# A change to a kernel

A Trainium2 kernel in Tile for eight cores. Each change is traced through the code before it is run; then its result is given, and at the end why.

## The inputs

From the reference program:

~~~python
D_MODEL = 1024
BATCH = 1
SEQ = 512
DEPTH = 2
CTX_LEN = 256
GRID_W = 64
HG_WIDTH = D_MODEL // 2
HG_DIM = 128
HG_HEADS = HG_WIDTH // HG_DIM
CHUNK = 64
DA_WIDTH = D_MODEL // 4
DA_HEADS = 4
DA_V = DA_WIDTH // DA_HEADS
DA_QK = DA_V // 2
DA_QK_WIDTH = DA_HEADS * 2 * DA_QK
Q_BLOCK = 128
ROPE_THETA = 10000.0
ROPE_AXIS_DIM = DA_QK // 2
FT_WIDTH = D_MODEL // 4
FT_GROUPS = 4
MIX_WIDTH = HG_WIDTH + DA_WIDTH + FT_WIDTH
IN_SPLITS = (HG_WIDTH, HG_WIDTH, HG_WIDTH, HG_WIDTH, HG_WIDTH, DA_QK_WIDTH, DA_QK_WIDTH, DA_WIDTH, FT_WIDTH)
IN_WIDTH = sum(IN_SPLITS)
FF_HIDDEN = ((8 * D_MODEL // 3 + 255) // 256) * 256
N_MOD = 6
EPS = 1e-6
kernel_name = "hymba_style_hgrn2_diffattn_fnet_dit"
_drawn_inputs = setup_float32
def setup_float32(seed: int = 0) -> dict:
    key = jax.random.key(0)
    ks = jax.random.split(key, 15)
    f32 = jnp.float32
    nrm = lambda k, s: jax.random.normal(k, s, f32)
    return {
        "x": nrm(ks[0], (BATCH, SEQ, D_MODEL)),
        "c": nrm(ks[1], (BATCH, D_MODEL)),
        "ctx": nrm(ks[2], (BATCH, CTX_LEN, D_MODEL)),
        "c_ctx": nrm(ks[3], (D_MODEL,)),
        "w_mod": nrm(ks[4], (DEPTH, D_MODEL, N_MOD * D_MODEL)) * (0.5 * D_MODEL ** -0.5),
        "b_mod": nrm(ks[5], (DEPTH, N_MOD * D_MODEL)) * 0.01,
        "norm_g": 1.0 + 0.02 * nrm(ks[6], (DEPTH, 4, D_MODEL)),
        "w_in": nrm(ks[7], (DEPTH, D_MODEL, IN_WIDTH)) * D_MODEL ** -0.5,
        "w_out": nrm(ks[8], (DEPTH, MIX_WIDTH, D_MODEL)) * MIX_WIDTH ** -0.5,
        "hg_lb_logits": 0.1 * nrm(ks[9], (2, DEPTH, HG_WIDTH)),
        "hg_onorm": 1.0 + 0.02 * nrm(ks[10], (DEPTH, HG_DIM)),
        "da_lambda": 0.1 * nrm(ks[11], (DEPTH, 4, DA_QK)),
        "da_subln": 1.0 + 0.02 * nrm(ks[12], (DEPTH, DA_V)),
        "w_ffn_in": nrm(ks[13], (DEPTH, D_MODEL, 2 * FF_HIDDEN)) * D_MODEL ** -0.5,
        "w_ffn_out": nrm(ks[14], (DEPTH, FF_HIDDEN, D_MODEL)) * FF_HIDDEN ** -0.5,
    }
def setup_float32(seed=0):
    import zlib
    import numpy as np
    out = dict(_drawn_inputs(seed))
    spreads = {}
    factors = {'norm_g': 3.05, 'hg_lb_logits': 8.0, 'hg_onorm': 8.0, 'da_subln': 8.0}
    for name, (base, spread) in spreads.items():
        noise = np.random.default_rng([zlib.crc32(name.encode()), seed]).standard_normal(out[name].shape)
        drawn = base * np.exp(spread * noise) if base else spread * noise
        out[name] = __import__('jax').numpy.asarray(drawn.astype(out[name].dtype))
    for name, factor in factors.items():
        out[name] = (out[name] * factor).astype(out[name].dtype)
    return out
def setup_inputs():
    return {k: jnp.asarray(v).astype(jnp.bfloat16) for k, v in setup_float32(0).items()}
~~~

## The kernel

This version passes the check below. Parts that the changes do not touch are left out, as marked.

~~~python
import math
import numpy as np
import ml_dtypes
import concourse.bass as bass
import concourse.tile as tile
from concourse import mybir
A = mybir.AluOpType
AF = mybir.ActivationFunctionType
AX = mybir.AxisListType
BF = mybir.dt.bfloat16
F32 = mybir.dt.float32
U8 = mybir.dt.uint8
RG = [list(range(8))]
D = 1024
EPS = 1e-6
NT = 96
LAT = 64
def input_shard_spec():
    tok = ("core_a", "core_b", "hbm")
    return {"x": (None, tok, None), "ctx": (None, tok, None)}
def _bf(a):
    return np.ascontiguousarray(np.asarray(a, dtype=np.float64).astype(np.float32)).astype(ml_dtypes.bfloat16)
# ... lines 23 to 33 left out
    j96 = np.zeros((96, 96))
# ... lines 35 to 68 left out
        for R in range(8):
# ... lines 70 to 83 left out
def kernel(tc: tile.TileContext, ins: dict, outs: list) -> None:
    nc = tc.nc
    ACT, DVE, POOL, PE, SP = nc.scalar, nc.vector, nc.gpsimd, nc.tensor, nc.sync
# ... lines 87 to 90 left out
    with tc.sbuf_pool(name="sb", bufs=1) as sb, tc.psum_pool(name="ps", bufs=1) as ps:
        def bank(shape, dt, name, tag="db"):
            return ps.tile(shape, dt, name=name, tag=tag, bufs=2)
        def dep(inst, on):
            tc.add_manual_dep(
                inst.ins, on.ins.name,
                mybir.DependencyInfo(mybir.DependencyClass.Sync, mybir.DependencyReason.DATA), reason="pace",
            )
        def after(inst, on):
            tc.add_manual_dep(
                inst.ins, on.ins.name,
                mybir.DependencyInfo(mybir.DependencyClass.NoSync, mybir.DependencyReason.DATA), reason="order",
            )
        flight = []
        def bulk(out, in_, gate=None, window=900000):
# ... lines 106 to 116 left out
            return d
        def exchange(items, stream=None):
            with tc.collective(
                replica_groups=RG, shared_outs=[o for o, _, _, _ in items], sems=len(items), stream=stream
            ) as cc:
                incs = []
                for (o, i, kind, pat), sem in zip(items, cc.sems):
                    incs.append(cc.remote_dma_broadcast_einops(o, i, remote_sem=sem, **{kind: pat}))
                for (o, i, kind, pat), sem, inc in zip(items, cc.sems, incs):
                    cc.wait_inc(sem, inc, acquire=[o])
        def wide(shape, dt, name):
            return ps.tile(shape, dt, name=name, tag="w", bufs=2)
        def sbt(shape, dt, name, tag=None, bufs=None):
            return sb.tile(shape, dt, name=name, tag=tag or name, bufs=bufs)
# ... lines 131 to 138 left out
        def load_mod(l, off, n, name, gate=None):
            w = sbt([128, 8, n], BF, "wm" + name, tag={256: "hTc", 512: "wfo1", 768: "wm1"}[n])
            b = sbt([1, n], BF, "bm" + name)
            bulk(b[:], bm[l : l + 1, bass.ds(pid * n + off, n)], gate)
            v = wm[l].rearrange("(p k) n -> p k n", p=128)
            s = 4 if n == 256 else 2
            for h in range(0, 8, s):
                bulk(w[:, h : h + s, :], v[:, h : h + s, bass.ds(pid * n + off, n)], gate)
            return w, b
# ... lines 148 to 159 left out
        ident = ij[:, 0:128]
        j96 = ij[0:96, 128:224]
        win, wout, wfi, wfo = ins["w_in"], ins["w_out"], ins["w_ffn_in"], ins["w_ffn_out"]
        def load_u(l, gate=None):
            t = sbt([128, 8, 256], BF, f"wu{l}", tag="wu")
            for h in range(2):
                k4 = slice(4 * h, 4 * h + 4)
                bulk(t[:, k4, :], win[l].rearrange("(k p) n -> p k n", p=128)[:, k4, 3328:3584], gate)
            return t
        def load_g(l, gate=None, t=None):
            if t is None:
                t = sbt([128, 8, 512], BF, f"wg{l}", tag="wg")
            v = win[l].rearrange("(k p) n -> p k n", p=128)
            for h in range(4):
                bulk(t[:, 2 * h : 2 * h + 2, :], v[:, 2 * h : 2 * h + 2, 1024:1536], gate)
            return t
        def load_in(l, gate=None):
            v = win[l].rearrange("(k p) n -> p k n", p=128)
            wq = sbt([128, 8, 128], BF, f"wq{l}", tag="wq")
            bulk(wq[:, :, 0:32], v[:, :, bass.ds(pid * 32 + 2560, 32)], gate)
            bulk(wq[:, :, 64:96], v[:, :, bass.ds(pid * 32 + 2816, 32)], gate)
            wn = sbt([128, 8, 448], BF, f"wn{l}", tag="wn")
            for h in range(2):
                k4 = slice(4 * h, 4 * h + 4)
                bulk(wn[:, k4, 0:128], v[:, k4, bass.ds(hh * 128, 128)], gate)
            for h in range(2):
                k4 = slice(4 * h, 4 * h + 4)
                bulk(wn[:, k4, 128:256], v[:, k4, bass.ds(dr * 512 + hh * 128 + 1536, 128)], gate)
            for h in range(2):
                k4 = slice(4 * h, 4 * h + 4)
                bulk(wn[:, k4, 256:384], v[:, k4, bass.ds(hh * 128 + 512, 128)], gate)
            bulk(wn[:, :, 384:448], v[:, :, bass.ds(hh * 64 + 3072, 64)], gate)
            return wn, wq
        def rotate(wq, gate=None):
            for b in (0, 64):
                src = wq[:, :, b : b + 32].rearrange("p k (a h i) -> p k a h i", a=2, h=2)
                dst = wq[:, :, b + 32 : b + 64].rearrange("p k (a h i) -> p k a h i", a=2, h=2)
                for ax in range(2):
                    i = POOL.tensor_scalar(
                        out=dst[:, :, ax, 0, :], in0=src[:, :, ax, 1, :], scalar1=-1.0, scalar2=None, op0=A.mult
                    )
                    if gate is not None:
                        after(i, gate)
                    i = POOL.tensor_copy(dst[:, :, ax, 1, :], src[:, :, ax, 0, :])
                    if gate is not None:
                        after(i, gate)
        def load_wout(l, gate=None):
            t = sbt([128, 8, D], BF, f"wo{l}", tag="wo")
            v = wout[l].rearrange("(k p) n -> p k n", p=128)
            for h in range(8):
                bulk(t[:, h : h + 1, :], v[:, h : h + 1, :], gate)
            return t
        def load_ffi(l, gate=None):
            t = sbt([128, 8, 704], BF, f"wfi{l}", tag="wfi")
            v = wfi[l].rearrange("(k p) n -> p k n", p=128)
            for h in range(4):
                bulk(t[:, 2 * h : 2 * h + 2, 0:352], v[:, 2 * h : 2 * h + 2, bass.ds(pid * 352, 352)], gate)
                bulk(t[:, 2 * h : 2 * h + 2, 352:704], v[:, 2 * h : 2 * h + 2, bass.ds(pid * 352 + 2816, 352)], gate)
            return t
        def load_ffo(l, js, gate=None):
            v = wfo[l].rearrange("(r q) n -> q r n", r=8)
            ts = []
            for j in js:
                n = 128 if j < 2 else 96
                t = sbt([128, 8, D], BF, f"wfo{l}_{j}", tag=f"wfo{j}" if j < 2 else "wo")
                for h in range(8):
                    bulk(t[0:n, h : h + 1, :], v[128 * j : 128 * j + n, h : h + 1, :], gate)
                ts.append(t)
            return ts
        wu0 = load_u(0)
        bd = sbt([128, 256], BF, "bd")
        bulk(bd[:], cst["bd"][:, :])
        in0 = load_in(0)
        nh = sbt([128, 16], F32, "nh")
        POOL.memset(nh[:], -0.5)
        ones1 = sbt([1, 2], BF, "ones1")
        POOL.memset(ones1[:], 1.0)
        cnum = sbt([128, 2], BF, "cnum")
        POOL.memset(cnum[:, 0:1], 1.0 / D)
        POOL.memset(cnum[:, 1:2], 1.0 / 128)
        th = sbt([128, 2, 8], F32, "cth")
        ACT.activation(th[:], cv[:], AF.Tanh, scale=0.5)
        sc2 = sbt([128, 2, 8], F32, "sc2")
        DVE.scalar_tensor_tensor(out=sc2[:], in0=th[:], scalar=1.0, in1=cv[:], op0=A.add, op1=A.mult)
        sct = sbt([128, 8, 2], BF, "sct")
        DVE.tensor_scalar(
            out=sct[:].rearrange("p k c -> p c k"), in0=sc2[:], scalar1=0.5, scalar2=None, op0=A.mult
        )
        def modulation(wb, nb, name, behind=None):
            w, b = wb
            p = bank([128, nb, 2], F32, "modp")
            for o in range(nb):
                for k in range(8):
                    i = PE.matmul(p[:, o, :], w[:, k, 128 * o : 128 * o + 128], sct[:, k, :], start=(k == 0), stop=False)
                    if behind is not None:
                        after(i, behind)
                PE.matmul(p[:, o, :], b[:, 128 * o : 128 * o + 128], ones1[:], start=False, stop=True)
            mine = sbt([128, nb, 2], F32, "mm" + name)
            DVE.tensor_copy(mine[:], p[:])
            every = sbt([128, 8, nb, 2], F32, "mod" + name)
            exchange([(every[:], mine[:], "repeat", "R p b c -> S p R b c")], "mod")
            return every[:].rearrange("p r b c -> p (r b) c")
        mod0a = modulation(wm0a, 2, "0a")
        idf = sbt([NT, NT], F32, "idf")
        DVE.tensor_copy(idf[:], ident[0:NT, 0:NT])
        xr = sbt([128, 8, NT], F32, "xr")
        xp = bank([128, 8, NT], BF, "xp")
        for k in range(8):
            PE.transpose(xp[:, k, :], xb[:, 128 * k : 128 * k + 128], ident[0:NT, 0:NT])
        DVE.tensor_copy(xr[:], xp[:])
        gp_ = bank([128, 64], BF, "gTp")
        PE.transpose(gp_[:], ng[:], ident[0:64, 0:64])
        gT = sbt([128, 2, 4, 8], F32, "gT")
        DVE.tensor_copy(gT[:].rearrange("p l g k -> p (l g k)"), gp_[:])
        junk = sbt([128, 8, NT], BF, "junkt", tag="junk2")
        def rstd_of(ssq, n, w, dim, eps, name):
            t = sbt([n, w], F32, name + "_t")
            if dim == 1:
                DVE.tensor_scalar(out=t[:], in0=ssq, scalar1=eps, scalar2=None, op0=A.add)
            else:
                POOL.tensor_scalar(out=t[:], in0=ssq, scalar1=1.0 / dim, scalar2=eps, op0=A.mult, op1=A.add)
            r = sbt([n, w], F32, name + "_r")
            POOL.tensor_tensor(out=r[:], in0=t[:], in1=nh[0:n, 0:w], op=A.pow)
            return r
        def spread(r, n, w, name):
            p = bank([128, w, n], F32, "rb" + name)
            for h in range(w):
                PE.matmul(p[:, h, :], r[:, h : h + 1].to_broadcast([n, 128]), idf[0:n, 0:n], start=True, stop=True)
            return p
        def inv_rms(src, n, eps, name):
            sq = sbt([128, 8, NT], BF, "sq" + name, tag="sq", bufs=2)
            ACT.activation(sq[:, :, 0:n], src, AF.Square)
            p = bank([NT, 1], F32, "ss" + name)
            for k in range(8):
                PE.matmul(p[0:n, :], sq[:, k, 0:n], cnum[:, 0:1], start=(k == 0), stop=(k == 7))
            return spread(rstd_of(p[0:n, :], n, 1, 1, eps, "rs" + name), n, 1, name)
        def pieces(n):
            r = [(0, 4, 0, LAT), (4, 8, 0, LAT)]
            return r if n == LAT else r + [(0, 8, LAT, NT - LAT)]
        def vec(v, lo, w, k=8):
            c = 0 if lo == 0 else 1
            return v[:, :, c : c + 1].to_broadcast([128, k, w])
        def row(p, lo, w, k=8):
            return p[:, 0:1, lo : lo + w].to_broadcast([128, k, w])
        def spans(n):
            return ((0, LAT, DVE),) if n == LAT else ((0, LAT, DVE), (LAT, NT - LAT, DVE))
        def scale_of(mod, so, l, gi, name):
            t = sbt([128, 8, 2], F32, name)
            DVE.scalar_tensor_tensor(
                out=t[:], in0=mod[:, 8 * so : 8 * so + 8, :], scalar=1.0,
                in1=gT[:, l, gi, :].unsqueeze(2).to_broadcast([128, 8, 2]), op0=A.add, op1=A.mult,
            )
            return t
        def gate_of(mod, so, l, gi, name):
            t = sbt([128, 8, 2], F32, name)
            DVE.tensor_tensor(
                out=t[:], in0=mod[:, 8 * so : 8 * so + 8, :],
                in1=gT[:, l, gi, :].unsqueeze(2).to_broadcast([128, 8, 2]), op=A.mult,
            )
            return t
        def make_hT(n, a_v, b_v, name, rb=None):
            if rb is None:
                rb = inv_rms(xr[:, :, 0:n], n, EPS, "n" + name)
            xa = sbt([128, 8, NT], F32, "xa" + name, tag="xa")
            for lo, w, E in spans(n):
                E.tensor_tensor(
                    out=xa[:, :, lo : lo + w], in0=xr[:, :, lo : lo + w], in1=vec(a_v, lo, w), op=A.mult
                )
            hT = sbt([128, 8, n], BF, "hT" + name, tag="hTown")
            for k0, k1, lo, w in pieces(n):
                v = xa[:, k0:k1, lo : lo + w]
                DVE.tensor_tensor(out=v, in0=v, in1=row(rb, lo, w, k1 - k0), op=A.mult)
                DVE.tensor_tensor(
                    out=hT[:, k0:k1, lo : lo + w], in0=v, in1=vec(b_v[:, k0:k1, :], lo, w, k1 - k0), op=A.add
                )
            return hT
        def gather_hT(hT, n, name):
            tl = sbt([128, 8, 8, LAT], BF, f"hTl{name}", tag="hTl")
            t2 = None
            items = [(tl[:, k : k + 4], hT[:, k : k + 4, 0:LAT], "repeat", "R p k f -> S p k R f") for k in (0, 4)]
            if n > LAT:
                t2 = sbt([128, 8, 8, NT - LAT], BF, f"hTc{name}", tag="hTc")
                items.append((t2[:], hT[:, :, LAT:NT], "repeat", "R p k f -> S p k R f"))
            exchange(items, "hT")
            return tl, t2
        qr = sbt([128, 768], BF, "qr")
        kr = sbt([128, 768], BF, "kr")
        POOL.memset(qr[:], 0.0)
        POOL.memset(kr[:], 0.0)
        def mixer(l, hT, wu, wg, wins, last, early, hook, tail):
            n = LAT if last else NT
            wn, wq = wins
            parts = gather_hT(hT, NT, f"m{l}")
            lat = parts[0][:].rearrange("p k r t -> p k (r t)")
            ctx = parts[1][:].rearrange("p k r t -> p k (r t)")
            up = bank([128, 2, NT], F32, "up")
            for ct in range(2):
                for k in range(8):
                    PE.matmul(
                        up[:, ct, :], wu[:, k, 128 * ct : 128 * ct + 128], hT[:, k, :], start=(k == 0), stop=(k == 7)
                    )
            uT = sbt([128, 2, NT], BF, f"uT{l}", tag="uT")
# ... lines 362 to 402 left out
            def natural(tiles):
                for i in tiles:
                    p = bank([128, 448], F32, "natp")
                    for k in range(8):
                        lhs = lat[:, k, 128 * i : 128 * i + 128] if i < 4 else ctx[:, k, 128 * i - 512 : 128 * i - 384]
                        after(PE.matmul(p[:], lhs, wn[:, k, :], start=(k == 0), stop=(k == 7)), qlast)
                    done = ACT.copy(nat[:, i, :], p[:, 0:384])
                    DVE.tensor_copy(va[:, i, 0:64], p[:, 384:448])
                return done
# ... lines 412 to 418 left out
            Q = sbt([128, 768], BF, f"Q{l}", tag="Q")
            qth = sbt([128, 768], BF, f"qth{l}", tag="qth")
            vn = sbt([128, 6, 128], BF, f"vn{l}", tag="vn")
            tot2 = sbt([128, 384], F32, f"tot{l}_1", tag="tot1")
            def flips(p, col, tiles, vals=False):
                for i in tiles:
                    j = 3 - i if i < 4 else 9 - i
# ... lines 426 to 508 left out
            def da_step():
                if da:
                    da.pop(0)()
# ... lines 512 to 556 left out
            P = sbt([128, 6, 128], BF, f"P{l}", tag="P")
# ... lines 558 to 604 left out
            AC = sbt([128, 2, 512], BF, f"AC{l}", tag="AC")
# ... lines 606 to 622 left out
            for c in range(8):
                t, h = c // 2, 64 * (c % 2)
                jobs.append((0, 0, c, P[:, t, h : h + 64], t))
                if t % 2:
                    jobs.append((1, 0, c, A128[:, t // 2, h : h + 64], t - 1))
                if t >= 2:
                    for i in range(2):
                        jobs.append((2, 0, c, A256[:, i, 64 * c - 256 : 64 * c - 192], i))
                for i in range(2):
                    jobs.append((3 + (c >= 4), 0, c, AC[:, i, 64 * c : 64 * c + 64], 4 + i))
                if not last:
                    t = 4 + c // 4
                    h = 32 * (c % 4)
                    jobs.append((0, 1, c, P[:, t, h : h + 32], t))
                    if t == 5:
                        jobs.append((1, 1, c, A128[:, 2, h : h + 32], 4))
            jobs.sort(key=lambda j: j[0])
            for i, (_, part, c, lhs, t) in enumerate(jobs):
                same = [x for x, j in enumerate(jobs) if j[1] == part and j[2] // 4 == c // 4]
                o = op[0:LAT, c, :] if part == 0 else op[LAT:NT, c, :]
                pv = PE.matmul(o, lhs, vn[:, t, :], start=(i == same[0]), stop=(i == same[-1]))
            snd = sbt([NT, 8, 128], BF, f"snd{l}", tag="snd")
            for a in (0, 4):
# ... lines 646 to 650 left out
                DVE.copy_predicated(
                    snd[0:n, a : a + 4, :], dirm[0:n, 0:1].unsqueeze(1).to_broadcast([n, 4, 128]), mirror
                )
            orc = sbt([NT, 8, 128], BF, f"orc{l}", tag="orc")
            exchange([(orc[0:n], snd[0:n], "rearrange", "R p S f -> S p R f")], "hg")
            while da:
                da_step()
            tail(pv, dlast)
            gp = bank([128, 4, NT], F32, "gp")
            for h in range(4):
                for k in range(8):
                    PE.matmul(
                        gp[:, h, 0:n], wg[:, k, 128 * h : 128 * h + 128], hT[:, k, 0:n], start=(k == 0), stop=(k == 7)
                    )
            gth = sbt([128, 4, NT], BF, f"gth{l}", tag="gth")
            ACT.activation(gth[:, :, 0:n], gp[:, :, 0:n], AF.Tanh, scale=0.5)
            gg = sbt([128, 4, NT], F32, f"gg{l}", tag="gg")
            DVE.scalar_tensor_tensor(
                out=gg[:, :, 0:n], in0=gth[:, :, 0:n], scalar=1.0, in1=gp[:, :, 0:n], op0=A.add, op1=A.mult
            )
            DVE.tensor_scalar(
                out=gg[:, :, 0:n], in0=gg[:, :, 0:n], scalar1=ohb[:, l : l + 1], scalar2=None, op0=A.mult
            )
            mT = sbt([128, 8, NT], BF, f"mT{l}", tag="mT")
            yp = bank([128, 2, NT], F32, "yp")
            for t in range(2):
                for R in range(8):
                    for c in range(2):
                        PE.matmul(
                            yp[:, t, 0:n], aball[:, R, t, 128 * c : 128 * c + 128], ftc[:, R, c, 0:n],
                            start=(R == 0 and c == 0), stop=(R == 7 and c == 1),
                        )
            ACT.copy(mT[:, 6:8, 0:n], yp[:, :, 0:n])
            mix = sbt([NT, 256], BF, f"mix{l}", tag="mix")
            dT = bank([NT, 8, 68], BF, "dT")
            for R in range(8):
                PE.transpose(dT[0:n, R, 0:65], drc[:, R, 0:n], ident[0:65, 0:65])
            rl = sbt([NT, 8], F32, f"rl{l}", tag="rl")
            DVE.reciprocal(rl[0:n], dT[0:n, :, 64])
            rv = rl[0:n].rearrange("p (h m) -> p h m", m=2)[:, :, 1]
            DVE.tensor_scalar(out=rv, in0=rv, scalar1=nlam[0:n, l : l + 1], scalar2=None, op0=A.mult)
            o2 = sbt([NT, 4, 2, 64], F32, f"o2{l}", tag="o2")
            DVE.tensor_tensor(
                out=o2[0:n].rearrange("p h m d -> p (h m) d"), in0=dT[0:n, :, 0:64],
                in1=rl[0:n].unsqueeze(2).to_broadcast([n, 8, 64]), op=A.mult,
            )
            od = sbt([NT, 4, 64], F32, f"od{l}", tag="od")
            DVE.tensor_tensor(out=od[0:n], in0=o2[0:n, :, 0, :], in1=o2[0:n, :, 1, :], op=A.add)
            osq = sbt([NT, 4, 64], F32, f"osq{l}", tag="osq")
            DVE.tensor_tensor(out=osq[0:n], in0=od[0:n], in1=od[0:n], op=A.mult)
            dss = sbt([NT, 4], F32, f"dss{l}", tag="dss")
            DVE.tensor_reduce(out=dss[0:n], in_=osq[0:n], axis=AX.X, op=A.add)
            drs = rstd_of(dss[0:n], n, 4, 64, EPS, f"drs{l}")
            DVE.tensor_tensor(out=od[0:n], in0=od[0:n], in1=drs[:].unsqueeze(2).to_broadcast([n, 4, 64]), op=A.mult)
            DVE.tensor_tensor(
                out=mix[0:n, :].rearrange("p (h d) -> p h d", h=4), in0=od[0:n],
                in1=slb[0:n, l : l + 1, :].to_broadcast([n, 4, 64]), op=A.mult,
            )
            mp = bank([128, 2, n], BF, "mixp")
            for k in range(2):
                PE.transpose(mp[:, k, :], mix[0:n, 128 * k : 128 * k + 128], ident[0:n, 0:n])
            ACT.copy(mT[:, 4:6, 0:n], mp[:])
            ohp = bank([128, 4, NT], F32, "ohp")
            for h in range(4):
                PE.matmul(ohp[:, h, 0:n], orc[0:n, 2 * h, :], ident[0:n, 0:n], start=True, stop=False)
                PE.matmul(ohp[:, h, 0:n], orc[0:n, 2 * h + 1, :], j96[0:n, 0:n], start=False, stop=True)
            hsq = sbt([128, 4, NT], BF, f"hsq{l}", tag="hsq")
            ACT.activation(hsq[:, :, 0:n], ohp[:, :, 0:n], AF.Square)
            og = sbt([128, 4, NT], F32, f"og{l}", tag="og")
            DVE.tensor_tensor(out=og[:, :, 0:n], in0=ohp[:, :, 0:n], in1=gg[:, :, 0:n], op=A.mult)
            hs = bank([NT, 4], F32, "hs")
            for h in range(4):
                PE.matmul(hs[0:n, h : h + 1], hsq[:, h, 0:n], cnum[:, 1:2], start=True, stop=True)
            hb = spread(rstd_of(hs[0:n, :], n, 4, 1, EPS, f"hrs{l}"), n, 4, f"h{l}")
            DVE.tensor_tensor(out=mT[:, 0:4, 0:n], in0=og[:, :, 0:n], in1=hb[:], op=A.mult)
            return mT
        def residual(yp, n, g_v, eps, name, out=None):
            y = yp[:, :, 0:n]
            rb = inv_rms(y, n, eps, "y" + name)
            t = sbt([128, 8, NT], F32, "yt" + name, tag="ytmp")
            for lo, w, E in spans(n):
                E.tensor_tensor(out=t[:, :, lo : lo + w], in0=yp[:, :, lo : lo + w], in1=vec(g_v, lo, w), op=A.mult)
            for lo, w, E in spans(n):
                v = t[:, :, lo : lo + w]
                E.tensor_tensor(out=v, in0=v, in1=row(rb, lo, w), op=A.mult)
                o = (xr if out is None else out)[:, :, lo : lo + w]
                E.tensor_tensor(out=o, in0=xr[:, :, lo : lo + w], in1=v, op=A.add)
        def ffn(l, hT, n, wi, wo, cb=None):
            parts = gather_hT(hT, n, f"f{l}")
            hid = sbt([128, 3, 8, n], BF, f"hid{l}", tag="hid")
            for j in range(3):
                rj = 128 if j < 2 else 96
                gu = []
                for b, nm in ((0, "fg"), (352, "fu")):
                    p = wide([128, 768], F32, nm)
                    for lo, hi, o in ((0, LAT, 0),) if n == LAT else ((0, LAT, 0), (LAT, NT, 512)):
                        w = 8 * (hi - lo)
                        for k in range(8):
                            t = parts[0] if lo == 0 else parts[1]
                            mm = PE.matmul(
                                p[0:rj, o : o + w], wi[:, k, b + 128 * j : b + 128 * j + rj],
                                t[:, k].rearrange("p r t -> p (r t)"),
                                start=(k == 0), stop=(k == 7),
                            )
                    gu.append(p)
                    if cb is not None:
                        cb(mm)
                        cb = None
                W = 8 * n
                ft = sbt([128, 768], BF, f"ft{l}{j}", tag="ft", bufs=2)
                fs = sbt([128, 768], BF, f"fs{l}{j}", tag="fs", bufs=2)
                for lo, w, t0 in ((0, 512, 0),) if n == LAT else ((0, 512, 0), (512, 256, LAT)):
                    ACT.activation(ft[0:rj, lo : lo + w], gu[0][0:rj, lo : lo + w], AF.Tanh, scale=0.5)
                    DVE.scalar_tensor_tensor(
                        out=fs[0:rj, lo : lo + w], in0=ft[0:rj, lo : lo + w], scalar=1.0, in1=gu[0][0:rj, lo : lo + w],
                        op0=A.add, op1=A.mult,
                    )
                    DVE.tensor_tensor(
                        out=hid[0:rj, j, :, t0 : t0 + w // 8],
                        in0=fs[0:rj, lo : lo + w].rearrange("p (r t) -> p r t", r=8),
                        in1=gu[1][0:rj, lo : lo + w].rearrange("p (r t) -> p r t", r=8), op=A.mult,
                    )
            POOL.memset(hid[96:128, 2], 0.0)
            rec = sbt([128, 8, 3, n], BF, f"hrec{l}", tag="hrec")
            exchange([(rec[:], hid[:], "rearrange", "R p j S t -> S p R j t")])
            yp = wide([128, 8, 128], F32, "ffy")
            cnt = 0
            for j in range(3):
                rj = 128 if j < 2 else 96
                for R in range(8):
                    for b in range(8):
                        PE.matmul(
                            yp[:, b, 0:n], wo[j][0:rj, R, 128 * b : 128 * b + 128], rec[0:rj, R, j, :],
                            start=(cnt == 0 and b % 4 == 0), stop=(cnt == 23 and b % 4 == 3),
                        )
                    cnt += 1
            return yp
        def outproj(mT, n, w):
            yp = wide([128, 8, 128], F32, "opy")
            ks = [6, 7, 4, 5, 0, 1, 2, 3]
            for k in ks:
                for b in range(8):
                    PE.matmul(
                        yp[:, b, 0:n], w[:, k, 128 * b : 128 * b + 128], mT[:, k, 0:n],
                        start=(k == ks[0] and b % 4 == 0), stop=(k == ks[-1] and b % 4 == 3),
                    )
            return yp
        ssx = sbt([NT, 1], F32, "ssx")
        ACT.activation(junk[0:NT].rearrange("p a b -> p (a b)")[:, 0:512], xb[:, 0:512], AF.Square, accum_out=ssx[:])
        ssx2 = sbt([NT, 1], F32, "ssx2")
        ACT.activation(junk[0:NT].rearrange("p a b -> p (a b)")[:, 0:512], xb[:, 512:1024], AF.Square, accum_out=ssx2[:])
        DVE.tensor_tensor(out=ssx[:], in0=ssx[:], in1=ssx2[:], op=A.add)
        rb0 = spread(rstd_of(ssx[:], NT, 1, D, EPS, "rsx"), NT, 1, "x")
        xn = sbt([128, 8, NT], F32, "xn", tag="xa")
        for lo, w, E in spans(NT):
            E.tensor_tensor(out=xn[:, :, lo : lo + w], in0=xr[:, :, lo : lo + w], in1=row(rb0, lo, w), op=A.mult)
        a1 = scale_of(mod0a, 1, 0, 0, "a1_0")
        hT = sbt([128, 8, NT], BF, "hTm0", tag="hTown")
        for k0, k1, lo, w in pieces(NT):
            E = DVE if lo == 0 else POOL
            v = xn[:, k0:k1, lo : lo + w]
            E.tensor_tensor(out=v, in0=v, in1=vec(a1[:, k0:k1, :], lo, w, k1 - k0), op=A.mult)
            hlast = E.tensor_tensor(
                out=hT[:, k0:k1, lo : lo + w], in0=v, in1=vec(mod0a[:, k0:k1, :], lo, w, k1 - k0), op=A.add
            )
        rotate(in0[1], hlast)
        ldf = sbt([128, 1], F32, "ldf")
        DVE.tensor_tensor(out=ldf[:], in0=lbl[:, 1:2], in1=lbl[:, 0:1], op=A.subtract)
# ... lines 819 to 824 left out
        DVE.tensor_scalar(out=fco[:, 1, 0:1], in0=ldt[:], scalar1=-0.25, scalar2=0.25, op0=A.mult, op1=A.add)
        DVE.tensor_scalar(out=fco[:, 1, 1:2], in0=ldt[:], scalar1=0.25, scalar2=0.75, op0=A.mult, op1=A.add)
        DVE.tensor_scalar(out=fco[:, 1, 2:3], in0=fco[:, 1, 0:1], scalar1=-0.5, scalar2=None, op0=A.mult)
        DVE.tensor_scalar(out=fco[:, 1, 3:4], in0=fco[:, 1, 0:1], scalar1=0.5, scalar2=None, op0=A.mult)
# ... lines 829 to 836 left out
        ftc = sbt([96, 8, 2, 96], BF, "ftc")
        wg0 = sbt([128, 8, 512], BF, "wg0", tag="wg")
        nlam = sbt([NT, 2], F32, "nlam")
        ohb = sbt([128, 2], F32, "ohb")
        def early0(g):
            bulk(rope[:], cst["rope"][:, :], g)
            bulk(flip[:], cst["flip"][bass.ds(pid, 1)].rearrange("o p f -> p (o f)"), g)
# ... lines 844 to 850 left out
            bulk(ftc[:].rearrange("p a b c -> p (a b c)"), cst["ft"][bass.ds(pid, 1)].rearrange("o p f -> p (o f)"), g)
        st = {}
        def hook0(gate):
            st["wm0b"] = load_mod(0, 2048, 512, "0b", gate)
            st["wo"] = load_wout(0, gate)
            st["wfi"] = load_ffi(0, gate)
            st["wm1"] = load_mod(1, 0, 768, "1", gate)
            st["wfo"] = load_ffo(0, (0,), gate)
        def tail0(pe, dv):
            m = st["m"] = modulation(st["wm0b"], 4, "0b", pe)
            st["g1"] = gate_of(m, 0, 0, 1, "g1_0")
            st["a2"] = scale_of(m, 2, 0, 2, "a2_0")
            st["g2"] = gate_of(m, 3, 0, 3, "g2_0")
            m1 = st["m1"] = modulation(st["wm1"], 6, "1", pe)
            st["a1_1"] = scale_of(m1, 1, 1, 0, "a1_1")
            st["g1_1"] = gate_of(m1, 2, 1, 1, "g1_1")
            st["a2_1"] = scale_of(m1, 4, 1, 2, "a2_1")
            st["g2_1"] = gate_of(m1, 5, 1, 3, "g2_1")
            st["wfo"] += load_ffo(0, (1,))
            lpr = sbt([NT, 2, 2, 32], F32, "lpr")
            lv = dlb[:].rearrange("p l (a b d) -> p l a b d", a=2, b=2)
            for l in range(2):
                i = DVE.tensor_tensor(out=lpr[:, l], in0=lv[:, l, :, 0, :], in1=lv[:, l, :, 1, :], op=A.mult)
                after(i, dv)
            lsm = sbt([NT, 2, 2], F32, "lsm")
            i = DVE.tensor_reduce(out=lsm[:], in_=lpr[:], axis=AX.X, op=A.add)
            after(i, dv)
            lex = sbt([NT, 2, 2], F32, "lex")
            i = ACT.activation(lex[:], lsm[:], AF.Exp)
            lam_init = [0.8 - 0.6 * math.exp(-0.3 * l) for l in range(2)]
            for l in range(2):
                i = DVE.scalar_tensor_tensor(
                    out=nlam[:, l : l + 1], in0=lex[:, l, 1:2], scalar=-lam_init[l], in1=lex[:, l, 0:1],
                    op0=A.add, op1=A.subtract,
                )
                after(i, dv)
                i = DVE.tensor_scalar(
                    out=slb[:, l, :], in0=slb[:, l, :], scalar1=1.0 - lam_init[l], scalar2=None, op0=A.mult
                )
                after(i, dv)
            i = DVE.tensor_scalar(out=ohb[:], in0=onb[:], scalar1=0.5, scalar2=None, op0=A.mult)
            after(i, dv)
        mT = mixer(0, hT, wu0, wg0, in0, False, early0, hook0, tail0)
        m = st["m"]
        m1 = st["m1"]
        residual(outproj(mT, NT, st["wo"]), NT, st["g1"], EPS, "m0")
        wfo0 = st["wfo"] + load_ffo(0, (2,))
        hT = make_hT(NT, st["a2"], m[:, 8:16, :], "f0")
        nx = {}
        def next_in(g):
            nx["in"] = load_in(1, g)
            nx["u"] = load_u(1, g)
            nx["g"] = load_g(1, g)
        residual(ffn(0, hT, NT, st["wfi"], wfo0, next_in), NT, st["g2"], 4 * EPS, "f0")
        in1, wu1, wg1 = nx["in"], nx["u"], nx["g"]
        rotate(in1[1])
        hT = make_hT(NT, st["a1_1"], m1[:, 0:8, :], "m1")
        def hook1(gate):
            st["wo1"] = load_wout(1, gate)
            st["wfi1"] = load_ffi(1, gate)
            st["wfo1"] = load_ffo(1, (0, 1), gate)
        mT = mixer(1, hT, wu1, wg1, in1, True, lambda g: None, hook1, lambda pe, dv: None)
        residual(outproj(mT, LAT, st["wo1"]), LAT, st["g1_1"], EPS, "m1")
        wfo1 = st["wfo1"] + load_ffo(1, (2,))
        hT = make_hT(LAT, st["a2_1"], m1[:, 24:32, :], "f1")
        finT = sbt([128, 8, LAT], BF, "finT")
        residual(ffn(1, hT, LAT, st["wfi1"], wfo1), LAT, st["g2_1"], 4 * EPS, "f1", finT)
        fp = bank([LAT, 8, 128], BF, "fp")
        for k in range(8):
            PE.transpose(fp[:, k, :], finT[:, k, :], ident)
        fin = sbt([LAT, 8, 128], BF, "fin", tag="xa")
        ACT.copy(fin[:, 0:4], fp[:, 0:4])
        DVE.tensor_copy(fin[:, 4:8], fp[:, 4:8])
        fall = sbt([LAT, 8, D], BF, "fall", tag="wo")
        exchange([(fall[:], fin[:].rearrange("p a b -> p (a b)"), "repeat", "R p f -> S p R f")])
        SP.dma_start(out=outs[0][0].rearrange("(r p) d -> p r d", r=8), in_=fall[:])
~~~

## The check

Each version is built for the chip and then run in the instruction-level simulator with its race detector on. The run must end, and the outputs must be finite and agree with the reference within bounds. A version can fail by a data race, a semaphore race, a deadlock, NaN or inf, wrong values, a read of memory that it has not written, or a refusal by the build. The simulator fills memory that was never written with NaN and refuses most reads of bytes that still belong to an earlier tile. Tile gives a tile its slot at its first write; tiles of one tag take their slots in the order in which the code first writes them, while other ready work may be reordered; a deadlock over slots is found when the kernel is built. The race detector takes semaphore waits and drains, with what follows from them, as order. Queue order serves between TensorE's matmuls and transposes, except in the row-tile case below; on another engine it does not order a compute instruction's write after an earlier compute instruction's read, whatever the distance. It also counts as data races, when nothing orders them, two engines on one PSUM bank and 32-partition quadrant, reads included; two matmuls from different row tiles of one tiling mode into one bank and quadrant; and two Pool instructions in which different Q7 cores both read or both write the same 16 partitions, the cores being counted from each operand's start partition. A wait on an engine's compute instruction covers its earlier compute instructions. Most reads of SBUF or PSUM bytes last written under another tensor's name are refused, padding included.

## Change 1, to the kernel above

~~~diff
--- before.py
+++ after.py
@@ -234,7 +234,8 @@
         POOL.memset(nh[:], -0.5)
         ones1 = sbt([1, 2], BF, "ones1")
         POOL.memset(ones1[:], 1.0)
-        cnum = sbt([128, 2], BF, "cnum")
+        cnum = sbt([128, 3], BF, "cnum")
+        POOL.memset(cnum[:, 2:3], 2.0 / D)
         POOL.memset(cnum[:, 0:1], 1.0 / D)
         POOL.memset(cnum[:, 1:2], 1.0 / 128)
         th = sbt([128, 2, 8], F32, "cth")
@@ -272,12 +273,14 @@
         gT = sbt([128, 2, 4, 8], F32, "gT")
         DVE.tensor_copy(gT[:].rearrange("p l g k -> p (l g k)"), gp_[:])
         junk = sbt([128, 8, NT], BF, "junkt", tag="junk2")
+        kept = {}
         def rstd_of(ssq, n, w, dim, eps, name):
             t = sbt([n, w], F32, name + "_t")
             if dim == 1:
                 DVE.tensor_scalar(out=t[:], in0=ssq, scalar1=eps, scalar2=None, op0=A.add)
             else:
                 POOL.tensor_scalar(out=t[:], in0=ssq, scalar1=1.0 / dim, scalar2=eps, op0=A.mult, op1=A.add)
+            kept[name] = t
             r = sbt([n, w], F32, name + "_r")
             POOL.tensor_tensor(out=r[:], in0=t[:], in1=nh[0:n, 0:w], op=A.pow)
             return r
@@ -286,13 +289,6 @@
             for h in range(w):
                 PE.matmul(p[:, h, :], r[:, h : h + 1].to_broadcast([n, 128]), idf[0:n, 0:n], start=True, stop=True)
             return p
-        def inv_rms(src, n, eps, name):
-            sq = sbt([128, 8, NT], BF, "sq" + name, tag="sq", bufs=2)
-            ACT.activation(sq[:, :, 0:n], src, AF.Square)
-            p = bank([NT, 1], F32, "ss" + name)
-            for k in range(8):
-                PE.matmul(p[0:n, :], sq[:, k, 0:n], cnum[:, 0:1], start=(k == 0), stop=(k == 7))
-            return spread(rstd_of(p[0:n, :], n, 1, 1, eps, "rs" + name), n, 1, name)
         def pieces(n):
             r = [(0, 4, 0, LAT), (4, 8, 0, LAT)]
             return r if n == LAT else r + [(0, 8, LAT, NT - LAT)]
@@ -317,22 +313,6 @@
                 in1=gT[:, l, gi, :].unsqueeze(2).to_broadcast([128, 8, 2]), op=A.mult,
             )
             return t
-        def make_hT(n, a_v, b_v, name, rb=None):
-            if rb is None:
-                rb = inv_rms(xr[:, :, 0:n], n, EPS, "n" + name)
-            xa = sbt([128, 8, NT], F32, "xa" + name, tag="xa")
-            for lo, w, E in spans(n):
-                E.tensor_tensor(
-                    out=xa[:, :, lo : lo + w], in0=xr[:, :, lo : lo + w], in1=vec(a_v, lo, w), op=A.mult
-                )
-            hT = sbt([128, 8, n], BF, "hT" + name, tag="hTown")
-            for k0, k1, lo, w in pieces(n):
-                v = xa[:, k0:k1, lo : lo + w]
-                DVE.tensor_tensor(out=v, in0=v, in1=row(rb, lo, w, k1 - k0), op=A.mult)
-                DVE.tensor_tensor(
-                    out=hT[:, k0:k1, lo : lo + w], in0=v, in1=vec(b_v[:, k0:k1, :], lo, w, k1 - k0), op=A.add
-                )
-            return hT
         def gather_hT(hT, n, name):
             tl = sbt([128, 8, 8, LAT], BF, f"hTl{name}", tag="hTl")
             t2 = None
@@ -636,7 +616,7 @@
                     jobs.append((0, 1, c, P[:, t, h : h + 32], t))
                     if t == 5:
                         jobs.append((1, 1, c, A128[:, 2, h : h + 32], 4))
-            jobs.sort(key=lambda j: j[0])
+            jobs.sort(key=lambda j: (1 - j[1], j[0]))
             for i, (_, part, c, lhs, t) in enumerate(jobs):
                 same = [x for x, j in enumerate(jobs) if j[1] == part and j[2] // 4 == c // 4]
                 o = op[0:LAT, c, :] if part == 0 else op[LAT:NT, c, :]
@@ -655,36 +635,10 @@
             exchange([(orc[0:n], snd[0:n], "rearrange", "R p S f -> S p R f")], "hg")
             while da:
                 da_step()
-            tail(pv, dlast)
-            gp = bank([128, 4, NT], F32, "gp")
-            for h in range(4):
-                for k in range(8):
-                    PE.matmul(
-                        gp[:, h, 0:n], wg[:, k, 128 * h : 128 * h + 128], hT[:, k, 0:n], start=(k == 0), stop=(k == 7)
-                    )
-            gth = sbt([128, 4, NT], BF, f"gth{l}", tag="gth")
-            ACT.activation(gth[:, :, 0:n], gp[:, :, 0:n], AF.Tanh, scale=0.5)
-            gg = sbt([128, 4, NT], F32, f"gg{l}", tag="gg")
-            DVE.scalar_tensor_tensor(
-                out=gg[:, :, 0:n], in0=gth[:, :, 0:n], scalar=1.0, in1=gp[:, :, 0:n], op0=A.add, op1=A.mult
-            )
-            DVE.tensor_scalar(
-                out=gg[:, :, 0:n], in0=gg[:, :, 0:n], scalar1=ohb[:, l : l + 1], scalar2=None, op0=A.mult
-            )
-            mT = sbt([128, 8, NT], BF, f"mT{l}", tag="mT")
-            yp = bank([128, 2, NT], F32, "yp")
-            for t in range(2):
-                for R in range(8):
-                    for c in range(2):
-                        PE.matmul(
-                            yp[:, t, 0:n], aball[:, R, t, 128 * c : 128 * c + 128], ftc[:, R, c, 0:n],
-                            start=(R == 0 and c == 0), stop=(R == 7 and c == 1),
-                        )
-            ACT.copy(mT[:, 6:8, 0:n], yp[:, :, 0:n])
             mix = sbt([NT, 256], BF, f"mix{l}", tag="mix")
             dT = bank([NT, 8, 68], BF, "dT")
             for R in range(8):
-                PE.transpose(dT[0:n, R, 0:65], drc[:, R, 0:n], ident[0:65, 0:65])
+                after(PE.transpose(dT[0:n, R, 0:65], drc[:, R, 0:n], ident[0:65, 0:65]), pv)
             rl = sbt([NT, 8], F32, f"rl{l}", tag="rl")
             DVE.reciprocal(rl[0:n], dT[0:n, :, 64])
             rv = rl[0:n].rearrange("p (h m) -> p h m", m=2)[:, :, 1]
@@ -706,14 +660,40 @@
                 out=mix[0:n, :].rearrange("p (h d) -> p h d", h=4), in0=od[0:n],
                 in1=slb[0:n, l : l + 1, :].to_broadcast([n, 4, 64]), op=A.mult,
             )
+            gp = bank([128, 4, NT], F32, "gp")
+            for h in range(4):
+                for k in range(8):
+                    PE.matmul(
+                        gp[:, h, 0:n], wg[:, k, 128 * h : 128 * h + 128], hT[:, k, 0:n], start=(k == 0), stop=(k == 7)
+                    )
+            gth = sbt([128, 4, NT], BF, f"gth{l}", tag="gth")
+            ACT.activation(gth[:, :, 0:n], gp[:, :, 0:n], AF.Tanh, scale=0.5)
+            gg = sbt([128, 4, NT], F32, f"gg{l}", tag="gg")
+            DVE.scalar_tensor_tensor(
+                out=gg[:, :, 0:n], in0=gth[:, :, 0:n], scalar=1.0, in1=gp[:, :, 0:n], op0=A.add, op1=A.mult
+            )
+            DVE.tensor_scalar(
+                out=gg[:, :, 0:n], in0=gg[:, :, 0:n], scalar1=ohb[:, l : l + 1], scalar2=None, op0=A.mult
+            )
+            mT = sbt([128, 8, NT], BF, f"mT{l}", tag="mT")
+            yp = bank([128, 2, NT], F32, "yp")
+            for t in range(2):
+                for R in range(8):
+                    for c in range(2):
+                        PE.matmul(
+                            yp[:, t, 0:n], aball[:, R, t, 128 * c : 128 * c + 128], ftc[:, R, c, 0:n],
+                            start=(R == 0 and c == 0), stop=(R == 7 and c == 1),
+                        )
+            ACT.copy(mT[:, 6:8, 0:n], yp[:, :, 0:n])
+            tail(pv, dlast)
+            ohp = bank([128, 4, NT], F32, "ohp")
+            for h in range(4):
+                PE.matmul(ohp[:, h, 0:n], orc[0:n, 2 * h, :], ident[0:n, 0:n], start=True, stop=False)
+                PE.matmul(ohp[:, h, 0:n], orc[0:n, 2 * h + 1, :], j96[0:n, 0:n], start=False, stop=True)
             mp = bank([128, 2, n], BF, "mixp")
             for k in range(2):
                 PE.transpose(mp[:, k, :], mix[0:n, 128 * k : 128 * k + 128], ident[0:n, 0:n])
             ACT.copy(mT[:, 4:6, 0:n], mp[:])
-            ohp = bank([128, 4, NT], F32, "ohp")
-            for h in range(4):
-                PE.matmul(ohp[:, h, 0:n], orc[0:n, 2 * h, :], ident[0:n, 0:n], start=True, stop=False)
-                PE.matmul(ohp[:, h, 0:n], orc[0:n, 2 * h + 1, :], j96[0:n, 0:n], start=False, stop=True)
             hsq = sbt([128, 4, NT], BF, f"hsq{l}", tag="hsq")
             ACT.activation(hsq[:, :, 0:n], ohp[:, :, 0:n], AF.Square)
             og = sbt([128, 4, NT], F32, f"og{l}", tag="og")
@@ -724,20 +704,70 @@
             hb = spread(rstd_of(hs[0:n, :], n, 4, 1, EPS, f"hrs{l}"), n, 4, f"h{l}")
             DVE.tensor_tensor(out=mT[:, 0:4, 0:n], in0=og[:, :, 0:n], in1=hb[:], op=A.mult)
             return mT
-        def residual(yp, n, g_v, eps, name, out=None):
-            y = yp[:, :, 0:n]
-            rb = inv_rms(y, n, eps, "y" + name)
-            t = sbt([128, 8, NT], F32, "yt" + name, tag="ytmp")
-            for lo, w, E in spans(n):
-                E.tensor_tensor(out=t[:, :, lo : lo + w], in0=yp[:, :, lo : lo + w], in1=vec(g_v, lo, w), op=A.mult)
-            for lo, w, E in spans(n):
-                v = t[:, :, lo : lo + w]
-                E.tensor_tensor(out=v, in0=v, in1=row(rb, lo, w), op=A.mult)
-                o = (xr if out is None else out)[:, :, lo : lo + w]
-                E.tensor_tensor(out=o, in0=xr[:, :, lo : lo + w], in1=v, op=A.add)
-        def ffn(l, hT, n, wi, wo, cb=None):
+        def ew(out, a, b, n, op):
+            for lo, w in ((0, LAT),) if n == LAT else ((0, LAT), (LAT, NT - LAT)):
+                DVE.tensor_tensor(
+                    out=out[:, :, lo : lo + w], in0=a[:, :, lo : lo + w], in1=b(lo, w), op=op,
+                )
+        def sums(p, c, sq, n, w):
+            for k in range(8):
+                PE.matmul(p[0:n, c : c + 1], sq[:, k, 0:n], cnum[:, w : w + 1], start=(k == 0), stop=(k == 7))
+        def gated(yp, n, g_v, eps, name):
+            ss = bank([NT, 4], F32, "ss" + name, "hb")
+            sq = sbt([128, 8, NT], BF, "sq" + name, tag="sq", bufs=2)
+            for k in (0, 4):
+                ACT.activation(sq[:, k : k + 4, 0:n], yp[:, k : k + 4, 0:n], AF.Square)
+            sums(ss, 0, sq, n, 0)
+            z = sbt([128, 8, NT], F32, "z" + name, tag="fth")
+            ew(z, yp, lambda lo, w: vec(g_v, lo, w), n, A.mult)
+            r1 = rstd_of(ss[0:n, 0:1], n, 1, 1, eps, "r1" + name)
+            rb1 = spread(r1, n, 1, "1" + name)
+            return ss, z, r1, rb1
+        def step(x2, xa, yp, n, g_v, eps, a_v, b_v, name):
+            ss, z, r1, rb1 = gated(yp, n, g_v, eps, name)
+            xz = sbt([128, 8, NT], BF, "xz" + name, tag="xz")
+            ew(xz, xr, lambda lo, w: z[:, :, lo : lo + w], n, A.mult)
+            zz = sbt([128, 8, NT], BF, "zz" + name, tag="sq", bufs=2)
+            ACT.activation(zz[:, :, 0:n], z[:, :, 0:n], AF.Square)
+            sums(ss, 1, zz, n, 0)
+            sums(ss, 2, xz, n, 2)
+            v = sbt([n, 1], F32, "v" + name)
+            rr = sbt([n, 1], F32, "rr" + name)
+            DVE.tensor_tensor(out=rr[:], in0=r1[:], in1=r1[:], op=A.mult)
+            DVE.scalar_tensor_tensor(
+                out=v[:], in0=ss[0:n, 2:3], scalar=r1[:, 0:1], in1=x2[0:n, :], op0=A.mult, op1=A.add
+            )
+            x2n = sbt([n, 1], F32, "x2" + name)
+            DVE.scalar_tensor_tensor(
+                out=x2n[:], in0=ss[0:n, 1:2], scalar=rr[:, 0:1], in1=v[:], op0=A.mult, op1=A.add
+            )
+            r2 = sbt([n, 1], F32, "r2" + name)
+            POOL.tensor_tensor(out=r2[:], in0=x2n[:], in1=nh[0:n, 0:1], op=A.pow)
+            rb2 = spread(r2, n, 1, "2" + name)
+            za = sbt([128, 8, NT], F32, "za" + name, tag="f0")
+            ew(za, z, lambda lo, w: vec(a_v, lo, w), n, A.mult)
+            ew(za, za, lambda lo, w: row(rb1, lo, w), n, A.mult)
+            ew(za, za, lambda lo, w: xa[:, :, lo : lo + w], n, A.add)
+            hT = sbt([128, 8, n], BF, "hT" + name, tag="hTown")
+            for k0, k1, lo, w in pieces(n):
+                v = za[:, k0:k1, lo : lo + w]
+                DVE.tensor_tensor(out=v, in0=v, in1=row(rb2, lo, w, k1 - k0), op=A.mult)
+                DVE.tensor_tensor(
+                    out=hT[:, k0:k1, lo : lo + w], in0=v, in1=vec(b_v[:, k0:k1, :], lo, w, k1 - k0), op=A.add
+                )
+            def update():
+                ew(z, z, lambda lo, w: row(rb1, lo, w), n, A.mult)
+                ew(xr, xr, lambda lo, w: z[:, :, lo : lo + w], n, A.add)
+            return hT, x2n, update
+        def prescale(a_v, n, name):
+            xa = sbt([128, 8, NT], F32, "xa" + name, tag="xa")
+            ew(xa, xr, lambda lo, w: vec(a_v, lo, w), n, A.mult)
+            return xa
+        def ffn(l, hT, n, wi, wo, cb=None, between=None):
             parts = gather_hT(hT, n, f"f{l}")
+            between()
             hid = sbt([128, 3, 8, n], BF, f"hid{l}", tag="hid")
+            POOL.memset(hid[96:128, 2], 0.0)
             for j in range(3):
                 rj = 128 if j < 2 else 96
                 gu = []
@@ -770,9 +800,8 @@
                         in0=fs[0:rj, lo : lo + w].rearrange("p (r t) -> p r t", r=8),
                         in1=gu[1][0:rj, lo : lo + w].rearrange("p (r t) -> p r t", r=8), op=A.mult,
                     )
-            POOL.memset(hid[96:128, 2], 0.0)
-            rec = sbt([128, 8, 3, n], BF, f"hrec{l}", tag="hrec")
-            exchange([(rec[:], hid[:], "rearrange", "R p j S t -> S p R j t")])
+            rec = sbt([128, 3, 8, n], BF, f"hrec{l}", tag="hrec")
+            exchange([(rec[:, j], hid[:, j], "rearrange", "R p S t -> S p R t") for j in range(3)], "hid")
             yp = wide([128, 8, 128], F32, "ffy")
             cnt = 0
             for j in range(3):
@@ -780,7 +809,7 @@
                 for R in range(8):
                     for b in range(8):
                         PE.matmul(
-                            yp[:, b, 0:n], wo[j][0:rj, R, 128 * b : 128 * b + 128], rec[0:rj, R, j, :],
+                            yp[:, b, 0:n], wo[j][0:rj, R, 128 * b : 128 * b + 128], rec[0:rj, j, R, :],
                             start=(cnt == 0 and b % 4 == 0), stop=(cnt == 23 and b % 4 == 3),
                         )
                     cnt += 1
@@ -801,7 +830,7 @@
         ACT.activation(junk[0:NT].rearrange("p a b -> p (a b)")[:, 0:512], xb[:, 512:1024], AF.Square, accum_out=ssx2[:])
         DVE.tensor_tensor(out=ssx[:], in0=ssx[:], in1=ssx2[:], op=A.add)
         rb0 = spread(rstd_of(ssx[:], NT, 1, D, EPS, "rsx"), NT, 1, "x")
-        xn = sbt([128, 8, NT], F32, "xn", tag="xa")
+        xn = sbt([128, 8, NT], F32, "xn", tag="f0")
         for lo, w, E in spans(NT):
             E.tensor_tensor(out=xn[:, :, lo : lo + w], in0=xr[:, :, lo : lo + w], in1=row(rb0, lo, w), op=A.mult)
         a1 = scale_of(mod0a, 1, 0, 0, "a1_0")
@@ -861,6 +890,7 @@
             st["g1"] = gate_of(m, 0, 0, 1, "g1_0")
             st["a2"] = scale_of(m, 2, 0, 2, "a2_0")
             st["g2"] = gate_of(m, 3, 0, 3, "g2_0")
+            st["xa"] = prescale(st["a2"], NT, "0")
             m1 = st["m1"] = modulation(st["wm1"], 6, "1", pe)
             st["a1_1"] = scale_of(m1, 1, 1, 0, "a1_1")
             st["g1_1"] = gate_of(m1, 2, 1, 1, "g1_1")
@@ -893,28 +923,39 @@
         mT = mixer(0, hT, wu0, wg0, in0, False, early0, hook0, tail0)
         m = st["m"]
         m1 = st["m1"]
-        residual(outproj(mT, NT, st["wo"]), NT, st["g1"], EPS, "m0")
+        yp = outproj(mT, NT, st["wo"])
+        hT, x2, update = step(kept["rsx"], st["xa"], yp, NT, st["g1"], EPS, st["a2"], m[:, 8:16, :], "f0")
         wfo0 = st["wfo"] + load_ffo(0, (2,))
-        hT = make_hT(NT, st["a2"], m[:, 8:16, :], "f0")
         nx = {}
         def next_in(g):
             nx["in"] = load_in(1, g)
             nx["u"] = load_u(1, g)
             nx["g"] = load_g(1, g)
-        residual(ffn(0, hT, NT, st["wfi"], wfo0, next_in), NT, st["g2"], 4 * EPS, "f0")
+        def between0():
+            update()
+            st["xa1"] = prescale(st["a1_1"], NT, "1")
+        yp = ffn(0, hT, NT, st["wfi"], wfo0, next_in, between0)
+        hT, x2, update = step(x2, st["xa1"], yp, NT, st["g2"], 4 * EPS, st["a1_1"], m1[:, 0:8, :], "m1")
         in1, wu1, wg1 = nx["in"], nx["u"], nx["g"]
         rotate(in1[1])
-        hT = make_hT(NT, st["a1_1"], m1[:, 0:8, :], "m1")
+        def early1(gate):
+            update()
+            st["xa2"] = prescale(st["a2_1"], LAT, "2")
         def hook1(gate):
             st["wo1"] = load_wout(1, gate)
             st["wfi1"] = load_ffi(1, gate)
             st["wfo1"] = load_ffo(1, (0, 1), gate)
-        mT = mixer(1, hT, wu1, wg1, in1, True, lambda g: None, hook1, lambda pe, dv: None)
-        residual(outproj(mT, LAT, st["wo1"]), LAT, st["g1_1"], EPS, "m1")
+        mT = mixer(1, hT, wu1, wg1, in1, True, early1, hook1, lambda pe, dv: None)
+        yp = outproj(mT, LAT, st["wo1"])
+        hT, x2, update1 = step(x2, st["xa2"], yp, LAT, st["g1_1"], EPS, st["a2_1"], m1[:, 24:32, :], "f1")
         wfo1 = st["wfo1"] + load_ffo(1, (2,))
-        hT = make_hT(LAT, st["a2_1"], m1[:, 24:32, :], "f1")
+        yp = ffn(1, hT, LAT, st["wfi1"], wfo1, None, update1)
         finT = sbt([128, 8, LAT], BF, "finT")
-        residual(ffn(1, hT, LAT, st["wfi1"], wfo1), LAT, st["g2_1"], 4 * EPS, "f1", finT)
+        ss, z, r1, rb1 = gated(yp, LAT, st["g2_1"], 4 * EPS, "e")
+        for k0, k1, lo, w in pieces(LAT):
+            v = z[:, k0:k1, 0:LAT]
+            DVE.tensor_tensor(out=v, in0=v, in1=row(rb1, 0, LAT, 4), op=A.mult)
+            DVE.tensor_tensor(out=finT[:, k0:k1, :], in0=xr[:, k0:k1, 0:LAT], in1=v, op=A.add)
         fp = bank([LAT, 8, 128], BF, "fp")
         for k in range(8):
             PE.transpose(fp[:, k, :], finT[:, k, :], ident)
~~~

### Trace

1. Inventory, in diff order.
 - `cnum` grows from 2 to 3 columns; a POOL memset puts 2.0/D in column 2.
 - `kept[name] = t` keeps the mean-square tile of every `rstd_of`.
 - `inv_rms`, `make_hT` and `residual` go; `ew`, `sums`, `gated`, `step` and `prescale` replace them, using PSUM tags "hb" and "db" and SBUF tags "fth", "xz", "sq", "f0", "xa", "hTown".
 - `jobs.sort` puts part 1 first.
 - In `mixer`, the `dT`/`rl`/`o2`/`od`/`mix` block moves ahead of `gp`, `yp` and `tail`; `tail(pv, dlast)` moves behind `ACT.copy(mT[:, 6:8...])`; `ohp` moves ahead of `mixp`; the `dT` transposes get `after(..., pv)`.
 - `ffn`: `between()` added, the `hid` memset moves up, `rec` becomes [128, 3, 8, n], and the exchange becomes three items on stream "hid".
 - `xn` moves to tag "f0"; `tail0` gains a prescale; the driver is rewritten.

2. `cnum`. The three memsets cover columns 2, 0 and 1 on the same partitions, so each Q7 core writes only its own 16. `sums` uses `cnum[:, w : w + 1]` with w = 0 or 2; 2/1024 is exact in bf16. Every column read has been written.

3. Algebra of `step`. `kept["rsx"]` is ssx/D + EPS. Column 2 of `ss` is 2·mean(x·z), column 1 is mean(z²). `v` = r1·ss2 + x2 and `x2n` = rr·ss1 + v, so `x2n` is mean((x + z·r1)²) + EPS. `za` = z·a·rb1 + x·a, times rb2, plus b. That is the old normalisation. For n = 64, `x2[0:n, :]` takes the first 64 tokens, the latents. The values agree.

4. `ss`: three groups in one bank. Can one group's start clear another's bits? Each is eight matmuls, `start=(k == 0)`, `stop=(k == 7)`, traced in the order of columns 0, 1, 2. The Trainium skill's PSUM page says `first_mm` clears bits, not data, so finished columns survive a later start. Only `DVE` reads `ss`, so the rule against GPSIMD on PSUM is kept. `v` and `x2n` each have one PSUM tensor.

5. PSUM space. "db" is 2 banks. "w" holds [128, 8, 128] F32 = 4096 B, two banks, times 2 slots = 4. "hb" with 2 slots makes 8. Any further tag would be in a part left out, so the total cannot be closed here.

6. Can the delayed `update` deadlock on a slot? `rb1` holds one "db" slot and `z` holds "fth" until `update()` has read them. In mixer 1 that call sits in `early1`. Its instructions need only `z`, `rb1` and `xr`, all produced in `step`; the gate argument is unused. `rb2` frees its slot once `hT` is made, so `up` can take that one. No instruction in `update` needs a later "db" or "fth" tile, so no cycle shows in the printed lines.

7. Tag "xa": `xa0` is written in `tail0` and last read in the first `step`; `xa1` is written in `between0`, read in the second `step`; `xa2` is written in `early1`, read in the third; `fin` comes last. `xa2` fills 0:64 and only 0:64 is read. The tenants follow one another cleanly.

8. `ffn`. For j = 0, 1 all 128 rows of `hid` are written; for j = 2 DVE writes rows 0:96 and the memset rows 96:128. `hid[:, j]` is [128, 8, n], fitting "R p S t -> S p R t", and the reader uses `rec[0:rj, j, R, :]`, the same layout. Three items give three sems, each with its own `wait_inc`. `between` is given in both calls. The padding is written before it is sent.

9. `jobs.sort`. Part 1 (rows 64:96 of `op`) now precedes part 0. `same` is recomputed over the sorted list per part and bank half, so the first and last of each keep start and stop. Rows 0:64 are quadrants 0 and 1; rows 64:96 are quadrant 2. The starts clear disjoint quadrants.

10. The `tail` move: who writes what the moved block reads? In mixer 0 the order of the code is now: `dT` transposes; `DVE.reciprocal(rl[0:n], ...)`; then
 `DVE.tensor_scalar(out=rv, in0=rv, scalar1=nlam[0:n, l : l + 1], ...)`; then `o2`, `od`, `osq`, `dss`, `drs`; then `mix` from `slb[0:n, l : l + 1, :]`; then `gp`, `gth`, `gg` with `scalar1=ohb[:, l : l + 1]`; `yp`; and only then `tail(pv, dlast)`.
 `nlam` is created by `nlam = sbt([NT, 2], F32, "nlam")`, which writes nothing. Its printed write is in `tail0`: `DVE.scalar_tensor_tensor(out=nlam[:, l : l + 1], in0=lex[:, l, 1:2], ...)`. Likewise `ohb` is written by `DVE.tensor_scalar(out=ohb[:], in0=onb[:], ...)`, also in `tail0`. The diff's only edit to `tail0` is the added `prescale`.

11. Could reordering by Tile save this? Dependencies come from the traced order. With l = 0 the read of `nlam[0:96, 0:1]` is traced first, with no earlier writer; the write in `tail0` becomes a write after that read and must follow it. The reorder can therefore not bring the write forward. Before the change `tail(pv, dlast)` stood ahead of both reads, and the read-after-write edges followed from that; the move removes them.

12. Could an unseen line write these tiles? `nlam` and `ohb` are created just before `early0`, which is partly left out. Every printed line that fills them is in `tail0`, whose formulas overwrite them completely, so a prior fill would serve nothing, though it cannot be excluded. Even then, layer 0 would use a wrong lambda and scale, and `slb`, scaled in place by 1 − 0.2 = 0.8 in `tail0`, would be read unscaled. In mixer 1 (l = 1) all three are already written, so only layer 0 is hit.

13. Other moves in the mixer. `ohp` before `mixp` changes only the order of "db" tenants: `ohp` stays live until `og`, and `mixp` is freed by its `ACT.copy`. `gg` reads `gp` before `yp` needs the second next slot. The `after(..., pv)` edges go from later transposes to an earlier matmul on TensorE, so they close no loop.

14. Weighing. The first fault is the read of `nlam` (and then `ohb`) ahead of its first write in layer 0; it follows from program order, so it holds on every schedule. Since a tile gets its slot at its first write, the reader has neither written bytes nor a settled slot; that could also surface at the build as a refusal or a slot cycle, while NaN in `rl` would be its numeric face. The forecast is a read of unwritten memory.

Verdict before the run: it reads memory that it has not written, or goes out of bounds (chance of passing: 3 in 100).

### Result

The version read memory that it had not written, or went out of bounds.

~~~text
concourse.bass_interp.WorkerFailure: Worker process crashed during simulation: 1 (exit code 1)
Worker 1 raised RuntimeError: Attempt to read data for sbuf tensor nlam_254 (id: 52) accessed memory that's uninitialized
~~~

## Trying a fix

Step 10 found it: `nlam_254` (id 52) is the tile `nlam`, and worker 1 reports the layer-0 read as `scalar1` ahead of its write in `tail0`. `ohb` and `slb` share the slip. Their calculation must precede `mix`; splitting it off leaves the modulations at the moved `tail(pv, dlast)`.

~~~diff
--- before.py
+++ after.py
@@ -327,5 +327,5 @@
         POOL.memset(qr[:], 0.0)
         POOL.memset(kr[:], 0.0)
-        def mixer(l, hT, wu, wg, wins, last, early, hook, tail):
+        def mixer(l, hT, wu, wg, wins, last, early, hook, tail, lead=None):
             n = LAT if last else NT
             wn, wq = wins
@@ -636,4 +636,6 @@
             while da:
                 da_step()
+            if lead is not None:
+                lead(dlast)
             mix = sbt([NT, 256], BF, f"mix{l}", tag="mix")
             dT = bank([NT, 8, 68], BF, "dT")
@@ -898,4 +900,5 @@
             st["g2_1"] = gate_of(m1, 5, 1, 3, "g2_1")
             st["wfo"] += load_ffo(0, (1,))
+        def lead0(dv):
             lpr = sbt([NT, 2, 2, 32], F32, "lpr")
             lv = dlb[:].rearrange("p l (a b d) -> p l a b d", a=2, b=2)
@@ -921,5 +924,5 @@
             i = DVE.tensor_scalar(out=ohb[:], in0=onb[:], scalar1=0.5, scalar2=None, op0=A.mult)
             after(i, dv)
-        mT = mixer(0, hT, wu0, wg0, in0, False, early0, hook0, tail0)
+        mT = mixer(0, hT, wu0, wg0, in0, False, early0, hook0, tail0, lead0)
         m = st["m"]
         m1 = st["m1"]
~~~

All three parameter tiles are now traced as written before layer 0 reads them, and layer 1 finds both columns filled. The split part takes no PSUM and no new SBUF tag, and its edges point back to `dlast`. The first build got as far as simulation, so space was sufficient there. What remains is a fault hidden behind the early stop, such as interleaved groups in `ss` or a race in the new exchange; passing is more likely than not. Chance of passing: 76 in 100.

The patched version passed the check.

The run confirms that calling `lead(dlast)` ahead of `mix` cures the fault; the patched version was not run on a chip. It gives up the late place of the `lpr` to `ohb` lines, while the modulations stay late. The cause says that worker 1 "reports the layer-0 read as `scalar1`": the message names the tile and unwritten memory, and the layer and the operand come from the code. The printed lines show no further place to mend.

## Why change 1 failed

The deciding rule is that most reads of memory never written, this one by `DVE` among them, are refused; it comes from the check and the message. Tile takes dependencies from the order in which the code issues accesses, so a read traced before the tile's first write gets no producer. Before the change, the call `tail(pv, dlast)` ahead of the `gp` block protected the reads.

A chip's results would be harmed: by the code, layer 0 would scale with whatever bytes lay there and with an unscaled `slb` (not run).

The trace in hindsight. Steps 10 and 11 decided it, and both hold. Step 12 left open a fill in the omitted lines; the result settles that none covered the bytes of `nlam` read. For `ohb` the read stands after this one, so the failing run says nothing of it; by the code both it and `slb` were early, and the patched version calls `lead(dlast)` before all three reads.

Step 14's alternative of a refusal at the build is settled too: the program was built and simulated. Step 5 left the PSUM total open, and the build got through it. Steps 5 and 12 rested partly on left-out lines. Step 6 has one slip that does not change its conclusion: `xr` is not produced by the `step` call that returns `update`; before `early1` it was last written by the `update()` in `between0`.

To carry over. When a callback that writes constants is moved later, or a block that reads them earlier, list each tile the callback writes and check that every reader that needs the value still follows that write in the code; a bare tile creation writes nothing.
